# A change to a kernel

A Trainium2 kernel in raw Bass. Each change is traced through the code before it is run; then its result is given, and at the end why.

## The inputs

From the reference program:

~~~python
D_MODEL = 1024
BATCH = 1
SEQ = 256
DEPTH = 1
GRID_W = 64
CTX_LEN = 256
HEAD_DIM = 64
A_HEADS = 4
A_KV_HEADS = 2
A_WIDTH = A_HEADS * HEAD_DIM
A_KV_WIDTH = A_KV_HEADS * HEAD_DIM
HY_WIDTH = 256
HY_ORDER = 2
HY_IN = (HY_ORDER + 1) * HY_WIDTH
HY_BANDS = 16
HY_EMB_DIM = 1 + 2 * HY_BANDS
HY_HIDDEN = 64
HY_FILTER_CH = 2 * HY_ORDER * HY_WIDTH
HY_FAST_DECAY = 0.3
HY_SLOW_DECAY = 1.5
HY_TARGET = 1e-2
D_HEADS = 4
D_VALUE_DIM = 2 * HEAD_DIM
D_WIDTH = D_HEADS * D_VALUE_DIM
D_QK_WIDTH = D_HEADS * 2 * HEAD_DIM
MIX_WIDTH = A_WIDTH + HY_WIDTH + D_WIDTH
IN_SPLITS = (A_WIDTH, A_WIDTH + A_KV_WIDTH, A_WIDTH + 2 * A_KV_WIDTH, A_WIDTH + 2 * A_KV_WIDTH + HY_IN, A_WIDTH + 2 * A_KV_WIDTH + HY_IN + D_QK_WIDTH, A_WIDTH + 2 * A_KV_WIDTH + HY_IN + 2 * D_QK_WIDTH)
IN_WIDTH = A_WIDTH + 2 * A_KV_WIDTH + HY_IN + 2 * D_QK_WIDTH + D_WIDTH
D_FF = 2816
ROPE_THETA = 10000.0
Q_BLOCK = 128
EPS = 1e-6
DEPTH_2 = 2
HEAD_DIM_2 = D_MODEL // 16
SB_HEADS = 6
def setup_inputs(seed=0):
    out = dict(first_inputs(seed))
    for name, value in second_inputs(seed + 1).items():
        if name != "x":
            out[name + "_2"] = value
    return out
def setup_inputs(seed=0):
    import zlib
    import numpy as np
    out = dict(_drawn_inputs(seed))
    spreads = {}
    factors = {'norm1_g': 7.772,
     'norm2_g': 6.061,
     'qn_a': 8.0,
     'kn_a': 8.0,
     'qn_d': 8.0,
     'kn_d': 8.0,
     'lam_q1': 7.451,
     'lam_k1': 8.0,
     'lam_q2': 7.361,
     'lam_k2': 8.0,
     'hy_conv_b': 4.648,
     'hy_fb3': 5.408,
     'hy_freq': 8.0,
     'g_out': 6.52,
     'ffn_conv_b': 8.0,
     'sb_qn_g_2': 8.0,
     'sb_kn_g_2': 8.0,
     'ml_conv_b_2': 4.542,
     'ml_i_b_2': 64.0,
     'sg_vn_g_2': 64.0,
     'sg_b_2': 64.0,
     'out_g_2': 14.049,
     'norm2_g_2': 28.017}
    for name, (base, spread) in spreads.items():
        noise = np.random.default_rng([zlib.crc32(name.encode()), seed]).standard_normal(out[name].shape)
        drawn = base * np.exp(spread * noise) if base else spread * noise
        out[name] = jnp.asarray(drawn.astype(out[name].dtype))
    for name, factor in factors.items():
        out[name] = (out[name] * factor).astype(out[name].dtype)
    return out
~~~

## The kernel

This version passes the check below. Parts that the changes do not touch are left out, as marked.

~~~python
import math
from contextlib import ExitStack
import numpy as np
import concourse.bass as bass
from concourse import mybir
ALU = mybir.AluOpType
ACT = mybir.ActivationFunctionType
F32 = mybir.dt.float32
U32 = mybir.dt.uint32
AX = mybir.AxisListType
P = 128
D = 1024
KC = D // P
T = 256
# ... lines 15 to 24 left out
HY = 256
# ... lines 26 to 29 left out
LAYERS = 2
# ... lines 31 to 36 left out
PH = 8
NK = 128
TOPK = 16
EXPERTS = NK * NK
NSEL = PH * TOPK
WSLOTS = 3
WSIZE = 4096
ROW_TOKENS = 96
TD = T - ROW_TOKENS
GTOK = P // PH
RGROUPS = ROW_TOKENS // GTOK
ROWS = RGROUPS * TOPK
RING = 8
VALUE_LEAD = 8
XTILES = EXPERTS // P
XQ = XTILES // 4
# ... lines 53 to 59 stand in the diff
POOL_ROWS, SUM_LAG = 12, 9
DOTS_BEFORE, DOTS_NUM = 18, 4
EXP_AFTER, SELECT_AFTER = 20, 22
LOWER, UPPER = (0, 1, 2, 3), (4, 5, 6, 7)
# ... lines 64 to 68 left out
COUNTS = dict.fromkeys((
    "gate_in", "y2_done", "sbk_squared", "sbk_mean", "sbk_rooted", "sbk_ready",
    "ml_conv", "ml_exp", "gate_ln", "gate_lf", "gate_a", "m_ready", "ml_d", "ml_w", "ml_v", "expm", "sg_squared",
    "sg_v", "o_exp", "ws_masked", "best_sub", "best_exp", "gate_ready", "w_first"), 1)
COUNTS.update(dict.fromkeys(("sb_wexp", "sb_spm", "sb_w", "ml_d0", "ml_p"), 6))
# ... lines 74 to 80 stand in the diff
_at = 0
for _name, _n in [("bmod", 48), ("n1g", 8), ("n2g", 8), ("hcw", 18), ("hcb", 6), ("gout", 8),
                  ("fcw", 66), ("fcb", 22), ("fb1", 1), ("fb2", 1), ("freq", 1)]:
    C1[_name] = _at
# ... lines 85 to 95 left out
        self.full, self.free = full, free
# ... lines 97 to 104 left out
    def wait_full(self, eng, name):
        bank, n = self.where[name]
        eng.wait_ge(self.full[bank], n + 1)
    def wait_read(self, eng, name):
        bank, n = self.where[name]
        eng.wait_ge(self.free[bank], n + 1)
# ... lines 111 to 121 left out
def build(nc, ins, out):
    ctx = ExitStack()
    with ctx:
# ... lines 125 to 131 left out
        jobs = Jobs(psum_full, psum_free)
        XT = sb("XT", [P, KC, T])
        HT = sb("HT", [P, KC, T])
        arena = sb("arena", [P, ARENA])
        WR = arena[:, 0:WSLOTS * WSIZE].rearrange("p (n c) -> p n c", n=WSLOTS)
        SQF = arena[:, WSLOTS * WSIZE:MAIN]
# ... lines 138 to 140 left out
        def const(n):
            c_at[0] += n
            return KON[:, c_at[0] - n:c_at[0]]
        IDENT, ONES, NONES, LE, LT, NGE = (const(P) for _ in range(6))
        EROW = const(MLH * P)
        COS = const(TB * 32).rearrange("p (b d) -> p b d", b=TB)
        SIN = const(TB * 32).rearrange("p (b d) -> p b d", b=TB)
# ... lines 148 to 153 stand in the diff
        base = sb("base", [P, 1])
        a_at = [MAIN]
        def take(*shape):
            n = int(np.prod(shape))
            v = arena[:, a_at[0]:a_at[0] + n]
            a_at[0] += n
            assert a_at[0] <= ARENA, a_at[0]
            if len(shape) == 2:
                v = v.rearrange("p (a b) -> p a b", a=shape[0])
            if len(shape) == 3:
                v = v.rearrange("p (a b c) -> p a b c", a=shape[0], b=shape[1])
            return v
# ... lines 166 to 199 left out
        Y = view(cc_at, TB, D)
        QT = view(cc_at + 2048, 6, T)
        GAIN = view(kt_at, A_COLS)
        FW3 = view(pr_at, D)
        DECAY = view(pr_at + D, TB, HY)
        ABSH = view(kf_at, TB, 2, 512)
        UT = view(FH_at, 6, T)
        U = view(FH_at + 2048, TB, 768)
        AC = view(cc_at + 4096, 2, 512)
# ... lines 209 to 221 left out
        Y2 = take(TB, D)
# ... lines 223 to 225 left out
        WA = view(wa_at, XTILES, TD)
        QP = view(wa_at, 16, T)
        XG = view(wa_at + 16 * T, KC, T)
        a_at[0] = wa_at + 48 * TD
        SC = take(TB, 16 * NK)
        CAND = take(4, 256)
        SV = take(TB, 256)
        SI = take(TB, 256)
        SIF = take(TB, 256)
# ... lines 235 to 241 stand in the diff
        XNG = take(2, D)
        oh_at = a_at[0]
        OH = take(4, BATCH, P)
        SELT = take(3, T)
        YP = [view(oh_at, D), view(oh_at + D, D), XNG[:, 0, :], XNG[:, 1, :]]
        RC = small[:, 80:82]
        EG, GG, ACTV = (small[:, n * ROWS:(n + 1) * ROWS] for n in range(3))
# ... lines 249 to 254 left out
            "heads_rooted", "heads_ready", "score_max", "probs_mixed", "yf_ready", "y_squared", "y_mean",
            "y_rooted", "y_ready", "conv_a", "gelu_a", "gated")}
        LAYER_NAMES = (
            "columns_in", "layer_params_in", "keys_in", "gate_in", "sb_wexp", "y2_done", "l_squared", "l_added", "l_rooted",
# ... lines 259 to 265 stand in the diff
        now = [0]
        gathered = [sem(f"gathered{j}") for j in range(RING)]
        tick, out_written = sem("tick"), sem("out_written")
        def s(name):
            return S1[name] if name in S1 else S2[name]
        def since(name):
            return now[0] * COUNTS.get(name, 0)
# ... lines 273 to 278 left out
        ctx.enter_context(nc.allow_non_contiguous_dma("layouts"))
        block = ctx.enter_context(nc.Block())
        loads, first_tile = [], []
        ITEMS = [("A", b, h) for b in range(TB) for h in range(4)] + \
# ... lines 283 to 290 stand in the diff
            return SQF[:, 3072 + (t % 2) * 512:3584 + (t % 2) * 512] if t >= MODS_BEFORE_ATTENTION else \
                view(kt_at + A_COLS, 1024)[:, (t % 2) * 512:(t % 2 + 1) * 512]
        def item_parts(i):
            kind, b, h = ITEMS[i]
# ... lines 295 to 297 left out
        def mixes_before(i):
            return sum(ITEMS[n][0] == "D" for n in range(i))
        def bc(ap, *shape):
            return ap.broadcast_to(list(shape))
# ... lines 302 to 304 left out
        PAIRS = TB * PH
        @block.tensor
        def _(pe):
# ... lines 308 to 310 left out
            def begin(name, banks=range(8)):
                bank = banks[turn.get(tuple(banks), 0) % len(banks)]
                turn[tuple(banks)] = turn.get(tuple(banks), 0) + 1
                jobs.place(name, bank)
                n = jobs.where[name][1]
                if n:
                    pe.wait_ge(psum_free[bank], n)
                return psum[bank]
            def end(mm, name):
                mm.then_inc(psum_full[jobs.where[name][0]], 1)
                while used_up:
                    used_up.pop()["last"] = (psum_full[jobs.where[name][0]], jobs.where[name][1] + 1)
            def weights(src, width):
                n = len(loads)
                if callable(src):
                    src = src(now[0])
                tile = {"src": src, "width": width, "n": n, "last": None}
# ... lines 328 to 332 left out
            def mm(o, a, b, start, stop):
                return pe.matmul(o, a, b, start=start, stop=stop, skip_group_check=True)
# ... lines 335 to 375 left out
            def transposes(name, parts, rows=P, banks=range(8)):
                ps = begin(name, banks)
                for j, part in enumerate(parts):
                    last = pe.transpose(ps[0:rows, j * P:(j + 1) * P], part, IDENT)
                end(last, name)
# ... lines 381 to 617 left out
            for layer in range(LAYERS):
# ... lines 619 to 737 left out
                pe.wait_ge(s("y2_ready"), since("y2_ready") + 1)
# ... lines 739 to 746 left out
                for g in range(4):
                    if g == 2:
                        pe.wait_ge(s("y2_ready"), since("y2_ready") + 2)
# ... lines 750 to 754 left out
                for g in range(4):
                    if g % 2 == 1:
                        used_up.append(out_tiles[g // 2][0])
                    close_job(f"lo{g}", out_tiles[g // 2][1], HT, [g % 2 * 256, g % 2 * 256 + P], range(4))
                pe.wait_ge(s("keys_in"), since("keys_in") + 16)
                def sub_scores(t, b):
                    jobs.wait_read(pe, f"pq{2 * t + 1}")
                    name = f"sc{b}{t}"
                    ps = begin(name)
# ... lines 764 to 766 left out
                    end(last, name)
# ... lines 768 to 783 left out
                pe.wait_ge(s("l_normed"), since("l_normed") + 4)
                def expert_scores(q):
                    tile, w = weights(lambda layer: ins["peer_ut_2"][bass.ds(layer * (XQ * P) + q * P, P), :], WSIZE)
                    w = w.rearrange("p (k n) -> p k n", k=KC)
                    for a in range(2):
                        if a == 1:
                            used_up.append(tile)
                        ps = begin(f"u{2 * q + a}", LOWER)
                        for x in range(2):
                            c = (2 * a + x) * P
                            for k in range(KC):
# ... lines 795 to 804 stand in the diff
                        own = slice(b * NSEL, (b + 1) * NSEL)
                        transposes(f"sel{b}", [x[:, own] for x in (BI, BJ, GATE)], banks=UPPER)
                def gate_tiles(n):
                    pe.wait_ge(s("onehot"), since("onehot") + n + 1)
                    if n >= len(UPPER):
                        pe.wait_ge(s("g_stored"), since("g_stored") + n - len(UPPER) + 1)
                    ps = begin(f"g{n}", UPPER)
                    for x in range(BATCH):
                        last = mm(ps[:, x * P:(x + 1) * P], OH[:, 2 * (n % 2) + 1, x, :], OH[:, 2 * (n % 2), x, :], True, True)
                    end(last, f"g{n}")
                def expert_values(q):
# ... lines 816 to 818 left out
                    for a in range(4):
# ... lines 820 to 822 left out
                        for m in range(KC):
                            last = mm(psum[4 + m // 2][:, (m % 2) * T:(m % 2) * T + TD], w[:, a, m * P:(m + 1) * P],
                                      WA[:, i, :], i == 0 and m % 2 == 0, False)
                    last.then_inc(s("v_used"), 1)
                    tile["last"] = (s("v_used"), since("v_used") + q + 1)
                def row_values(g):
                    pe.wait_ge(s("yp_ready"), since("yp_ready") + g + 1)
                    for m in range(KC):
                        c = (m % 2) * T + TD + g * GTOK
                        last = mm(psum[4 + m // 2][:, c:c + GTOK], YP[g % 4][:, m * P:(m + 1) * P], SELG,
                                  False, g == RGROUPS - 1)
                        if g == RGROUPS - 1 and m % 2 == 1:
# ... lines 835 to 843 stand in the diff
                for n, bank in enumerate(UPPER):
                    jobs.place(f"y{n}", bank)
                    pe.wait_ge(psum_free[bank], jobs.where[f"y{n}"][1])
                due = [(g + 1) * XQ // RGROUPS + 2 for g in range(RGROUPS - 1)]
                for q in range(XQ):
                    expert_values(q)
                    if q in due:
                        row_values(due.index(q))
                row_values(RGROUPS - 1)
# ... lines 853 to 857 left out
        def _(act):
# ... lines 859 to 864 left out
            def copy_out(name, dst, src):
                jobs.wait_full(act, name)
                act.activation(dst, src, ACT.Copy).then_inc(psum_free[jobs.where[name][0]], 1)
            def bank(name):
                return psum[jobs.where[name][0]]
            def free(name):
                return psum_free[jobs.where[name][0]]
            act.wait_ge(s("params_in"), 32)
            act.activation(CE[:, :, :], CS[:, :, :], ACT.Exp, scale=-1.0).then_inc(s("silu_exp"), 1)
            def modulation_row(t):
# ... lines 875 to 877 left out
                act.activation(mod_rows(t), bank(f"modr{t}")[:, :], ACT.Copy).then_inc(free(f"modr{t}"), 1)
# ... lines 879 to 940 left out
            for g in range(3):
                jobs.wait_full(act, f"ut{g}")
                act.activation(U[:, :, g * 256:(g + 1) * 256],
                               bank(f"ut{g}")[:, :].rearrange("p (b c) -> p b c", b=TB),
                               ACT.Copy).then_inc(free(f"ut{g}"), 1)
# ... lines 946 to 984 left out
            act.activation(y_squares[:, :, 512:D], Y[:, :, 512:D], ACT.Square).then_inc(s("y_squared"), 1)
# ... lines 986 to 1000 left out
            for layer in range(LAYERS):
# ... lines 1002 to 1079 left out
                root("y2_rooted", y2_stats[:, :, SBH:16], lambda: act.wait_ge(s("y2_mean"), since("y2_mean") + 1))
# ... lines 1081 to 1089 left out
                act.activation(y2_stats[:, :, 0:SBH], y2_stats[:, :, 0:SBH], ACT.Sqrt).then_inc(s("y2_rooted"), 1)
# ... lines 1091 to 1102 left out
                for t in range(4):
                    for j in range(2):
                        m = 2 * t + j
                        copy_out(f"pq{m}", QP[:, 2 * m:2 * m + 2, :],
# ... lines 1107 to 1113 left out
                def row_activations(g):
                    act.wait_ge(s("row_summed"), since("row_summed") + POOL_ROWS)
                    act.wait_ge(s("rows_used"), since("rows_used") + (g + 1) * TOPK - POOL_ROWS)
                    own = ACTV[:, g * TOPK:(g + 1) * TOPK]
                    act.activation(own, own, ACT.Gelu_apprx_tanh).then_inc(s("row_acts"), 1)
                def expert_activations(m):
                    ps = bank(f"u{m}")[:, 0:2 * TD].rearrange("p (i t) -> p i t", i=2)
# ... lines 1121 to 1124 left out
                    if done < TD:
                        last = act.activation(WA[:, 2 * m:2 * m + 2, done:TD], ps[:, :, done:TD],
                                              ACT.Gelu_apprx_tanh)
                    last.then_inc(s("acts_in") if done else free(f"u{m}"), 1)
                def gate_onehots(n):
                    act.wait_ge(s("onehot_raw"), since("onehot_raw") + n + 1)
                    for x in range(BATCH):
                        at = n * BATCH + x
                        rows = OH[:, 2 * (n % 2), x, :]
                        last = act.activation(rows, rows, ACT.Copy, scale=SELT[:, 2, at:at + 1])
                    last.then_inc(s("onehot"), 1)
                def gates_out(n):
                    jobs.wait_full(act, f"g{n}")
                    i = 2 * pairs_before(n)
                    act.activation(
# ... lines 1140 to 1154 stand in the diff
                        act.wait_ge(s("best_sub"), since("best_sub") + 1)
                        act.activation(GATE, GATE, ACT.Exp).then_inc(s("best_exp"), 1)
                    if m == SELECT_AFTER + 1:
                        for b in range(TB):
                            copy_out(f"sel{b}", SELT[:, :, b * P:(b + 1) * P],
# ... lines 1160 to 1162 left out
                        act.wait_ge(s("gate_moved"), layer * 32 + 16)
# ... lines 1164 to 1167 left out
                for g in range(RGROUPS):
                    row_activations(g)
                act.wait_ge(s("row_acts"), since("row_acts") + RGROUPS)
            for g in range(4):
                copy_out(f"xo{g}", Y2[:, :, g * 256:(g + 1) * 256],
                         bank(f"xo{g}")[:, :].rearrange("p (b c) -> p b c", b=TB))
        @block.vector
        def _(dve):
            begin_block()
            steps = Steps(dve, steps_dve)
            def bank(name):
                return psum[jobs.where[name][0]]
            def free(name):
                return psum_free[jobs.where[name][0]]
            def reading(name):
                jobs.wait_full(dve, name)
                return bank(name)
# ... lines 1185 to 1188 left out
            def mean_square(name, slot):
                ps = reading(name)
                dve.tensor_scalar(rstd[:, slot, :], ps[:, 0:T], 1.0 / D, EPS, ALU.mult, ALU.add
# ... lines 1192 to 1199 left out
            def lambda_dots():
# ... lines 1201 to 1203 left out
                dve.tensor_reduce(lam[:, 0:2], HTMP[:, 0:2, 0:HD], AX.X, ALU.add).then_inc(s("lam_dots"), 1)
# ... lines 1205 to 1390 left out
            def gate_tokens(order):
                for b in range(TB):
                    name = f"yi{order}{b}"
                    ps = reading(name)
                    dst = U[:, b, 0:HY] if order == 0 else Y[:, b, 256:512]
# ... lines 1396 to 1402 left out
            for i in range(len(ITEMS) + 1):
# ... lines 1404 to 1418 left out
                if i == 10:
# ... lines 1420 to 1423 left out
                    dve.sem_inc(s("y_done"), 1)
# ... lines 1425 to 1435 left out
            dve.sem_inc(s("y_done"), 1)
# ... lines 1437 to 1458 left out
            def conv_gate(f):
# ... lines 1460 to 1462 left out
                for j in range(2):
                    c = 2 * f + j
                    a, src = AC[:, f % 2, j * T:(j + 1) * T], ps[:, j * T:(j + 1) * T]
# ... lines 1466 to 1474 left out
                dve.sem_inc(s("conv_a"), 1)
            def gate(f):
# ... lines 1477 to 1481 left out
                dve.sem_inc(free(f"fv{f}"), 1)
# ... lines 1483 to 1501 left out
            for layer in range(LAYERS):
# ... lines 1503 to 1510 left out
                def inverse_columns(n):
# ... lines 1512 to 1515 left out
                    dve.sem_inc(s("column_ready"), 1)
# ... lines 1517 to 1526 left out
                for c in range(6):
                    name = f"mq{c}"
                    src = SQF[:, 2048 + c % 2 * T:2048 + (c % 2 + 1) * T]
                    dve.tensor_tensor(src, reading(name)[:, 0:T], rstd[:, 0, :], ALU.mult).then_inc(free(name), 1)
# ... lines 1531 to 1541 left out
                dve.sem_inc(s("ml_conv"), 1)
# ... lines 1543 to 1559 left out
                dve.tensor_copy(BC, ps[:, 0:12].rearrange("p (b h) -> p b h", b=TB)).then_inc(free("bc"), 1)
                jobs.wait_read(dve, "bc")
# ... lines 1562 to 1586 left out
                dve.sem_inc(s("ml_d"), 1)
# ... lines 1588 to 1647 left out
                dve.sem_inc(s("y2_done"), 1)
# ... lines 1649 to 1670 left out
                def normalise(part):
                    steps(dve.reciprocal(st[:, :, part], st[:, :, part]))
                    dve.tensor_tensor(y[:, :, part, :], y[:, :, part, :],
                                      bc(st[:, :, part].unsqueeze(3), P, TB, part.stop - part.start, HD),
                                      ALU.mult).then_inc(s("y2_ready"), 1)
                dve.wait_ge(s("y2_rooted"), since("y2_rooted") + 1)
# ... lines 1677 to 1681 left out
                dve.wait_ge(s("y2_rooted"), since("y2_rooted") + 2)
# ... lines 1683 to 1694 left out
                for g in range(4):
                    dve.tensor_tensor(HT[:, 2 * g:2 * g + 2, :], XG[:, 2 * g:2 * g + 2, :],
                                      bc(rstd[:, 0, :].unsqueeze(1), P, 2, T), ALU.mult
                                      ).then_inc(s("l_normed"), 1)
# ... lines 1699 to 1717 left out
                def choose(b, t):
                    jobs.wait_read(dve, f"sc{b}{t}")
                    top16([(SC[:, b, n * NK:(n + 1) * NK], SV[:, b, n * TOPK:(n + 1) * TOPK],
                            SI[:, b, n * TOPK:(n + 1) * TOPK]) for n in range(4 * t, 4 * t + 4)])
                    wide = (P, 2, TOPK, TOPK)
                    at = b * NSEL + t * 2 * TOPK
                    own, subs = slice(at, at + 2 * TOPK), slice(t * 4 * TOPK, (t + 1) * 4 * TOPK)
                    h0 = 2 * (t % 2)
                    sv, sif = (x[:, b, subs].rearrange("p (h c k) -> p h c k", c=2, k=TOPK) for x in (SV, SIF))
                    steps.later(dve.tensor_copy(SIF[:, b, subs], SI[:, b, subs].bitcast(U32)))
                    steps(dve.tensor_tensor(
                        CAND[:, h0:h0 + 2, :].rearrange("p h (a b) -> p h a b", a=TOPK),
                        bc(sv[:, :, 0, :].unsqueeze(3), *wide), bc(sv[:, :, 1, :].unsqueeze(2), *wide), ALU.add))
                    top16([(CAND[:, h0 + h, :], BV[:, at + h * TOPK:at + (h + 1) * TOPK],
                            BP[:, at + h * TOPK:at + (h + 1) * TOPK]) for h in range(2)])
                    ranks, numbers = (BA[:, own], BB[:, own]), (BI[:, own], BJ[:, own])
                    steps.later(dve.tensor_scalar(ranks[0].bitcast(U32), BP[:, own].bitcast(U32), 4, None,
                                                  ALU.logical_shift_right))
                    steps(dve.tensor_scalar(ranks[1].bitcast(U32), BP[:, own].bitcast(U32), 15, None,
                                            ALU.bitwise_and))
                    steps.later(dve.tensor_copy(ranks[0], ranks[0].bitcast(U32)))
                    steps(dve.tensor_copy(ranks[1], ranks[1].bitcast(U32)))
                    eqs, prods = ([x[:, 2 * n:2 * n + 2, :].rearrange("p h (k a) -> p h k a", k=TOPK)
                                   for n in range(2)] for x in (EQ, PROD))
                    found = [steps.later(dve.tensor_tensor(
                        eq, bc(rank.rearrange("p (h k) -> p h k", k=TOPK).unsqueeze(3), *wide),
                        bc(IOTA[:, 0:TOPK].unsqueeze(1).unsqueeze(1), *wide), ALU.is_equal)) for eq, rank in zip(eqs, ranks)]
                    picked = []
                    for half in range(2):
                        steps.wait(found[half])
                        picked.append(steps.later(dve.tensor_tensor(
                            prods[half], eqs[half], bc(sif[:, :, half, :].unsqueeze(2), *wide), ALU.mult)))
                    for half in range(2):
                        steps.wait(picked[half])
                        done = steps.later(dve.tensor_reduce(
                            numbers[half].rearrange("p (h k) -> p h k", k=TOPK), prods[half], AX.X, ALU.add))
                    steps.wait(done)
# ... lines 1755 to 1767 stand in the diff
                                                 accum_out=ACTV[:, n:n + 1]).then_inc(s("rows_used"), 1)
                def onehots(n):
                    if n >= 2:
                        jobs.wait_full(dve, f"g{n - 2}")
                    at = n * BATCH
                    dve.tensor_tensor(OH[:, 2 * (n % 2):2 * (n % 2) + 2, :, :],
                                      bc(SELT[:, 0:2, at:at + BATCH].unsqueeze(3), P, 2, BATCH, P),
                                      bc(IOTA.unsqueeze(1).unsqueeze(1), P, 2, BATCH, P), ALU.is_equal
                                      ).then_inc(s("onehot_raw"), 1)
                def gate_first(n):
# ... lines 1778 to 1783 left out
                    ps = reading(f"g{n}")
# ... lines 1785 to 1788 left out
                def gate_second(m):
# ... lines 1790 to 1792 left out
                    ps = reading(f"u{m}")[:, 0:2 * TD].rearrange("p (i t) -> p i t", i=2)
                    w = WA[:, 2 * m:2 * m + 2, 0:done]
                    dve.tensor_tensor(w, ps[:, :, 0:done], w, ALU.mult).then_inc(free(f"u{m}"), 1)
                def row_sums(first, count):
                    for n in range(first, first + count):
                        g, m = n // TOPK, ROWS + n
                        j = m % RING
                        y, w = YP[g % 4], ACTV[:, n:n + 1]
                        if n % TOPK == 0 and g >= 4:
                            dve.wait_ge(s("yp_used"), since("yp_used") + g - 3)
                        dve.wait_ge(gathered[j], layer * slot_uses(j) + (m // RING + 1) * 16)
                        if n % TOPK == 0:
                            dve.tensor_scalar(y, GR[j], w, None, ALU.mult).then_inc(s("rows_used"), 1)
                        else:
                            dve.scalar_tensor_tensor(y, GR[j], w, y, ALU.mult, ALU.add).then_inc(s("rows_used"), 1)
# ... lines 1808 to 1816 stand in the diff
                dve.tensor_tensor(gt, bv, bc(bv[:, :, 0:1], P, PAIRS, TOPK), ALU.subtract
                                  ).then_inc(s("best_sub"), 1)
                steps(dve.tensor_scalar(base[:, :], base[:, :], float(EXPERTS), None, ALU.add))
                row_dots(POOL_ROWS, 2)
                dve.wait_ge(s("best_exp"), since("best_exp") + 1)
                steps(dve.tensor_reduce(BP[:, 0:PAIRS], gt, AX.X, ALU.add))
                steps(dve.reciprocal(BP[:, 0:PAIRS], BP[:, 0:PAIRS]))
                dve.tensor_tensor(gt, gt, bc(BP[:, 0:PAIRS].unsqueeze(2), P, PAIRS, TOPK), ALU.mult
                                  ).then_inc(s("gate_ready"), 1)
                row_dots(POOL_ROWS + 2, DOTS_BEFORE - POOL_ROWS - 2)
# ... lines 1827 to 1831 left out
                for m in range(FIRST_GATED, PAIRS_U):
                    if gated_before(m):
                        gate_second(m)
                    for n in range(gated_before(m), gated_before(m + 1)):
# ... lines 1836 to 1838 left out
                        if n == GBATCHES - 1:
                            for last in range(GBATCHES - 4, GBATCHES):
                                jobs.wait_read(dve, f"g{last}")
                            dve.sem_inc(s("w_first"), 1)
                    upto = min(ROWS, DOTS_BEFORE + (m + 1 - FIRST_GATED) * DOTS_NUM // 2)
                    row_dots(dots, upto - dots)
                    dots = upto
                row_dots(dots, ROWS - dots)
                dve.wait_ge(s("gate_moved"), layer * 32 + 32)
                for g in range(RGROUPS):
                    own = slice(g * TOPK, (g + 1) * TOPK)
                    dve.wait_ge(s("row_acts"), since("row_acts") + g + 1)
                    steps(dve.tensor_tensor(ACTV[:, own], ACTV[:, own], GG[:, own], ALU.mult))
                    row_sums(g * TOPK, TOPK)
                for g in range(4):
                    ps = reading(f"y{g}")
# ... lines 1855 to 1860 left out
        @block.gpsimd
        def _(pool):
            begin_block()
            def slot_uses(j):
# ... lines 1865 to 1881 stand in the diff
                        n = m % ROWS
                        j = m % RING
                        if RING <= m < RING + POOL_ROWS:
                            pool.wait_ge(s("row_summed"), since("row_summed") + m - RING + 1)
                        elif m >= RING:
# ... lines 1887 to 1894 stand in the diff
                def add_squares(n):
                    two = SQ[:, 0, 0:2, :]
                    for g in (1, 2, 3):
                        pool.wait_ge(s("l_squared"), since("l_squared") + 4 * n + g + 1)
                        if g > 1:
                            pool.wait_ge(s("l_added"), since("l_added") + 3 * n + g - 1)
                        pool.tensor_tensor(two, two, SQ[:, 0, 2 * g:2 * g + 2, :], ALU.add
# ... lines 1902 to 1919 stand in the diff
                    pool.wait_ge(gathered[j], layer * slot_uses(j) + (n // RING + 1) * 16)
# ... lines 1921 to 1927 stand in the diff
                    if n >= 2:
                        gathers("peer_u_2", RING + n - 2, 1)
# ... lines 1930 to 1938 stand in the diff
        def _(sp):
            begin_block()
            def load(dst, src, name):
                sp.dma_start(dst, src).then_inc(s(name), 16)
            def stream(tile, before, src):
# ... lines 1944 to 1946 left out
                dst = WR[:, n % WSLOTS, 0:tile["width"]]
                if len(src.shape) == 3:
                    dst = dst.rearrange("p (a d) -> p a d", a=src.shape[1])
                sp.dma_start(dst, src).then_inc(weights_in[n % WSLOTS], 16)
            load(CS[:, :, :], ins["c"], "params_in")
            load(CP[:, :], ins["cols_1"], "params_in")
            for n, tile in enumerate(loads):
                stream(tile, loads[n - WSLOTS], tile["src"])
# ... lines 1955 to 1985 left out
            rows = out.rearrange("a (b p) d -> p (a b) d", p=P)
            for g in range(4):
                jobs.wait_read(sp, f"xo{g}")
                sp.dma_start(rows[:, :, g * 256:(g + 1) * 256], Y2[:, :, g * 256:(g + 1) * 256]
                             ).then_inc(out_written, 16)
            sp.wait_ge(out_written, 64)
def _tiles(w, width):
    k, n = w.shape
    return np.ascontiguousarray(w.reshape(k // P, P, n // width, width).transpose(2, 1, 0, 3)).reshape(
        n // width, P, (k // P) * width)
def _strip(w, cuts):
    return np.concatenate([_tiles(w[:, a:a + n], n)[0] for a, n in cuts], axis=1)
def _columns(v):
    v = np.asarray(v)
    return np.ascontiguousarray(v.reshape(-1, P).T)
def _pad(v):
    return np.concatenate([v.reshape(-1, 1), np.zeros((P - v.size, 1), v.dtype)])
def _constants():
    f = np.float32
    i = np.arange(P)
    le = (i[:, None] <= i[None, :]).astype(f)
    lt = (i[:, None] < i[None, :]).astype(f)
    nge = -(i[:, None] >= i[None, :]).astype(f)
    erow = np.zeros((P, MLH, P), f)
    for h in range(MLH):
        erow[h, h] = 1.0
    n_freq = HD // 4
    inv = (10000.0 ** (-np.arange(n_freq, dtype=f) / f(n_freq))).astype(f)
# ... lines 2014 to 2019 stand in the diff
    pos = t.astype(np.float64)
    tt = (pos / (T - 1))[:, None]
    w = 2.0 * math.pi * pos[:, None] / T
    bands = np.linspace(1e-4, 15, 16)
# ... lines 2024 to 2030 stand in the diff
    split = lambda m: m.reshape(TB, P, T).transpose(1, 0, 2)
    dft = np.stack([split(np.cos(th)), split(np.sin(th)), split(np.cos(th).T / T), split(np.sin(th).T / T)],
                   axis=1).astype(f)
    return consts, np.ascontiguousarray(decay), np.ascontiguousarray(dft)
def kernel(**inputs):
    import concourse.bacc as bacc
    from concourse.bass_utils import run_bass_kernel_spmd
    a = {k: np.asarray(v) for k, v in inputs.items()}
    cat = np.concatenate
    consts, decay, dft = _constants()
    channel = lambda x: np.ascontiguousarray(x[0].T.reshape(KC, P, T).transpose(1, 0, 2))
    w_in = a["w_in"][0]
    w_in = cat([w_in[:, 0:256], w_in[:, 1280:1792], w_in[:, 256:384], w_in[:, 1792:2304], w_in[:, 384:512],
                w_in[:, 2304:2816], w_in[:, 512:1280]], axis=1)
    w_up = a["w_up"][0]
    w_up = cat([w_up[:, 0:FF].reshape(D, FC // 2, 256), w_up[:, FF:].reshape(D, FC // 2, 256)], axis=2)
    w_down = a["w_down"][0].reshape(FC // 2, 2, P, D).transpose(0, 2, 1, 3).reshape(FC // 2, P, 2 * D)
    rep = lambda v, n: np.tile(v[0], n)
    gains = cat([rep(a["qn_a"], 4), rep(a["qn_d"], 8), rep(a["kn_a"], 2), rep(a["kn_d"], 8)])
    rows = cat([a["lam_q1"][0], a["lam_k1"][0], a["lam_q2"][0], a["lam_k2"][0], a["hy_bias"][0].reshape(-1)])
    every = lambda v: np.ascontiguousarray(np.broadcast_to(v, (P, v.shape[-1])))
    cols_1 = cat([_columns(a["b_mod"][0]), _columns(a["norm1_g"][0]), _columns(a["norm2_g"][0]),
                  _columns(a["hy_conv_w"][0]), _columns(a["hy_conv_b"][0]), _columns(a["g_out"][0]),
                  _columns(a["ffn_conv_w"][0]), _columns(a["ffn_conv_b"][0]),
                  _pad(a["hy_fb1"][0]), _pad(a["hy_fb2"][0]), _pad(a["hy_freq"][0])], axis=1)
    w2 = a["w_in_2"]
    w2 = cat([w2[:, :, 0:1152], w2[:, :, 1920:3212], w2[:, :, 1152:1920]], axis=2)
    cuts = Z_TILES + [(Z_COLS, 384), (Z_COLS + 384, 384)]
    cols_2 = [cat([_columns(a["norm1_g_2"][l]), _columns(a["norm2_g_2"][l]), _columns(a["ml_conv_w_2"][l]),
# ... lines 2060 to 2062 left out
                  axis=1) for l in range(LAYERS)]
    both = lambda f: np.ascontiguousarray(cat([f(l) for l in range(LAYERS)], axis=0))
    wide = lambda w: _strip(w, [(c, 512) for c in range(0, w.shape[1], 512)])
    arrays = {
        "x": channel(a["x"]), "ctx": channel(a["ctx"]),
        "c": np.ascontiguousarray(np.stack([a["c"][0], a["c_ctx"]]).reshape(2, KC, P).transpose(2, 1, 0)),
# ... lines 2069 to 2093 left out
~~~

## The check

Each version is built for the chip and then run in the instruction-level simulator with its race detector on. The run must end, and the outputs must be finite and agree with the reference within bounds. A version can fail by a data race, a semaphore race, a deadlock, NaN or inf, wrong values, a read of memory that it has not written, or a refusal by the build. The simulator fills memory that was never written with NaN and refuses most reads of bytes that still belong to an earlier tile. The race detector takes semaphore waits and drains, with what follows from them, as order. Queue order serves between TensorE's matmuls and transposes, except in the row-tile case below; on another engine it does not order a compute instruction's write after an earlier compute instruction's read, whatever the distance. It also counts as data races, when nothing orders them, two engines on one PSUM bank and 32-partition quadrant, reads included; two matmuls from different row tiles of one tiling mode into one bank and quadrant; and two Pool instructions in which different Q7 cores both read or both write the same 16 partitions, the cores being counted from each operand's start partition. A wait on an engine's compute instruction covers its earlier compute instructions. Most reads of SBUF or PSUM bytes last written under another tensor's name are refused, padding included.

## Change 1, to the kernel above

~~~diff
--- before.py
+++ after.py
@@ -53,7 +53,7 @@
 HALF = XTILES // 2
 BATCH = 4
 GBATCHES = TD // BATCH
-ARENA = 46204
+ARENA = 46196
 MAIN = WSLOTS * WSIZE + 4096
 PAIRS_U = XTILES // 2
 FIRST_GATED = 24
@@ -74,7 +74,7 @@
 COUNTS.update(dict.fromkeys(("l_rooted", "ml_ready", "y2_squared", "y2_mean", "y2_rooted", "y2_ready"), 2))
 COUNTS.update(dict.fromkeys(("onehot_raw", "onehot", "g_stored"), GBATCHES))
 COUNTS.update(columns_in=16, layer_params_in=16, keys_in=16, l_squared=8, l_added=6, l_normed=4, x_weighted=KC, z_weighted=KC, mq_scaled=6, column_ready=2, l_inverse=2, sb_exp=3,
-              idx_ready=4, row_product=POOL_ROWS, row_summed=POOL_ROWS, v_used=XQ, row_acts=RGROUPS,
+              idx_ready=4, idx_picked=1, chooser=1, replicated=RGROUPS, xng_ready=2 * RGROUPS, row_product=POOL_ROWS, row_summed=POOL_ROWS, v_used=XQ, row_acts=RGROUPS,
               acts_in=sum(gated_before(m) > 0 for m in range(PAIRS_U)), yp_ready=RGROUPS, yp_used=RGROUPS - 1,
               rows_used=2 * ROWS - POOL_ROWS)
 C1 = {}
@@ -148,6 +148,7 @@
         IOTA = const(P)
         SELG = const(GTOK)
         PAIR = const(2)
+        OWN = const(PH)
         ZT = const(T)
         rstd = sb("rstd", [P, 2, T])
         small = sb("small", [P, 3 * ROWS])
@@ -235,7 +236,9 @@
         EQ = take(4, 256)
         PROD = take(4, 256)
         BA, BB, BP, BV, BI, BJ, GATE, EIDX = (take(TB * NSEL) for _ in range(8))
-        XNS = take(D)
+        XR = take(KC, P)
+        PICK = PROD.rearrange('p a b -> p (a b)')[:, 0:RGROUPS * NSEL]
+        CHOOSE = take(RGROUPS, P)
         assert a_at[0] <= wa_at + XTILES * TD
         a_at[0] = wa_at + XTILES * TD
         GR = [SQF[:, n * D:(n + 1) * D] for n in range(4)] + [take(D) for _ in range(RING - 4)]
@@ -259,7 +262,7 @@
             "l_normed", "x_weighted", "l_inverse", "column_ready", "z_weighted", "mq_scaled", "sbk_squared", "sbk_mean", "sbk_rooted", "sbk_ready", "sb_exp", "sb_spm", "sb_w",
             "ml_conv", "ml_exp", "ml_ready", "gate_ln", "gate_lf", "gate_a", "m_ready", "ml_d0", "ml_d",
             "ml_w", "ml_p", "ml_v", "expm", "sg_squared", "sg_v", "o_exp", "ws_masked", "y2_squared", "y2_mean",
-            "y2_rooted", "y2_ready", "best_sub", "best_exp", "idx_ready", "row_product", "row_summed", "rows_moved", "onehot_raw", "idx_moved", "gate_ready", "gate_moved",
+            "y2_rooted", "y2_ready", "best_sub", "best_exp", "idx_ready", "row_product", "row_summed", "xng_ready", "onehot_raw", "idx_picked", "chooser", "replicated", "gate_ready", "gate_moved",
             "onehot", "g_stored", "w_first", "acts_in", "v_used", "row_acts", "yp_ready",
             "yp_used", "rows_used")
         S2 = {n: sem(n) for n in LAYER_NAMES}
@@ -283,8 +286,9 @@
                 [("D", b, h) for b in range(TB) for h in range(4)]
         LF = GA[:, 0:2, 0:MLH]
         GATE_A = GA[:, 2:4, 0:MLH]
-        bounce = nc.dram_tensor("bounce", (2, ROW_TOKENS, NSEL), F32).ap()
-        row_tokens = nc.dram_tensor("row_tokens", (ROW_TOKENS, D), F32).ap()
+        bounce = nc.dram_tensor("bounce", (ROW_TOKENS, NSEL), F32).ap()
+        IDX_AFTER = 5
+        SPREAD_AFTER = [0, 1, 27, 34, 42, 50]
         QA = view(one_end, TB * 2, 2 * HD)
         STAT = view(one_end + 512, 4, 24)
         def mod_rows(t):
@@ -795,10 +799,27 @@
                                 last = mm(ps[:, x * TD:(x + 1) * TD], w[:, k, c:c + P], HT[:, k, 0:TD],
                                           k == 0, k == KC - 1)
                         end(last, f"u{2 * q + a}")
+                        if 2 * q + a in SPREAD_AFTER:
+                            spread_rows(SPREAD_AFTER.index(2 * q + a))
+                        if 2 * q + a == IDX_AFTER:
+                            row_indices()
                         if 2 * q + a == SELECT_AFTER:
                             selections()
                         for n in range(gated_before(2 * q + a), gated_before(2 * q + a + 1)):
                             gate_tiles(n)
+                def spread_rows(g):
+                    pe.wait_ge(s("replicated"), since("replicated") + g + 1)
+                    for half in range(2):
+                        transposes(f"xn{g}{half}", [XR[:, 4 * half + j, :] for j in range(4)], banks=UPPER)
+                def row_indices():
+                    pe.wait_ge(s("idx_ready"), since("idx_ready") + 4)
+                    pe.wait_ge(s("chooser"), since("chooser") + 1)
+                    for half in range(2):
+                        ps = begin(f"ix{half}", UPPER)
+                        for j in range(RGROUPS // 2):
+                            last = mm(ps[:, j * NSEL:(j + 1) * NSEL],
+                                      CHOOSE[:, half * RGROUPS // 2 + j, :], EIDX[:, NSEL:2 * NSEL], True, True)
+                        end(last, f"ix{half}")
                 def selections():
                     pe.wait_ge(s("gate_ready"), since("gate_ready") + 1)
                     for b in range(TB):
@@ -835,9 +856,6 @@
                             end(last, f"y{m // 2}")
                     if g < RGROUPS - 1:
                         last.then_inc(s("yp_used"), 1)
-                for half in range(2):
-                    transposes(f"xn{half}", [HT[:, 4 * half + j, TD:T] for j in range(4)], rows=ROW_TOKENS,
-                               banks=UPPER)
                 for q in range(XQ):
                     expert_scores(q)
                 pe.wait_ge(s("w_first"), since("w_first") + 1)
@@ -1140,15 +1158,29 @@
                         WA[:, i:XTILES, n * BATCH:(n + 1) * BATCH].rearrange("p i t -> p t i"),
                         bank(f"g{n}")[:, :].rearrange("p (x i) -> p x i", x=BATCH)[:, :, i:XTILES], ACT.Copy
                         ).then_inc(s("g_stored"), 1)
-                for half in range(2):
-                    copy_out(f"xn{half}", XNS[0:ROW_TOKENS, half * 512:(half + 1) * 512],
-                             bank(f"xn{half}")[0:ROW_TOKENS, :])
+                def replicate(g):
+                    own = HT[:, :, TD + g * GTOK:TD + (g + 1) * GTOK]
+                    act.activation(XR.rearrange("p c (t h) -> p c t h", h=PH), bc(own.unsqueeze(3), P, KC, GTOK, PH),
+                                   ACT.Copy).then_inc(s("replicated"), 1)
+                act.wait_ge(s("l_normed"), since("l_normed") + 4)
+                replicate(0)
+                def rows_spread(g):
+                    if g >= 2:
+                        act.wait_ge(s("rows_used"), since("rows_used") + (g - 1) * TOPK - POOL_ROWS)
+                    for half in range(2):
+                        jobs.wait_full(act, f"xn{g}{half}")
+                        act.activation(XNG[:, g % 2, half * 512:(half + 1) * 512], bank(f"xn{g}{half}")[:, :],
+                                       ACT.Copy).then_inc(s("xng_ready"), 1)
                 def row_sum(n):
                     act.wait_ge(s("row_product"), since("row_product") + n + 1)
                     act.activation(GR[n % RING], GR[n % RING], ACT.Copy, accum_out=ACTV[:, n:n + 1]
                                    ).then_inc(s("row_summed"), 1)
                 for m in range(PAIRS_U):
                     expert_activations(m)
+                    if m in SPREAD_AFTER:
+                        rows_spread(SPREAD_AFTER.index(m))
+                    if m + 1 in SPREAD_AFTER:
+                        replicate(SPREAD_AFTER.index(m + 1))
                     if 0 <= m - SUM_LAG < POOL_ROWS:
                         row_sum(m - SUM_LAG)
                     if m == EXP_AFTER:
@@ -1755,13 +1787,13 @@
                     if b == 1:
                         steps(dve.scalar_tensor_tensor(BA[:, own], BI[:, own], float(NK), BJ[:, own],
                                                        ALU.mult, ALU.add))
-                        steps(dve.tensor_scalar(BA[:, own], BA[:, own], base[:, 0:1], None, ALU.add))
-                        dve.tensor_copy(EIDX[:, own].bitcast(U32), BA[:, own]).then_inc(s("idx_ready"), 1)
+                        dve.tensor_scalar(EIDX[:, own], BA[:, own], base[:, 0:1], None, ALU.add
+                                          ).then_inc(s("idx_ready"), 1)
                 def row_dots(first, count):
                     for n in range(first, first + count):
                         g, j = n // TOPK, n % RING
                         if n % TOPK == 0 or n == POOL_ROWS:
-                            dve.wait_ge(s("rows_moved"), layer * (16 + RGROUPS * 16) + 16 + max(g + 1, 2) * 16)
+                            dve.wait_ge(s("xng_ready"), since("xng_ready") + 2 * (g + 1))
                         dve.wait_ge(gathered[j], layer * slot_uses(j) + (n // RING + 1) * 16)
                         dve.tensor_tensor_reduce(out=GR[j], in0=GR[j], in1=XNG[:, g % 2, :], scale=1.0,
                                                  scalar=0.0, op0=ALU.mult, op1=ALU.add,
@@ -1808,9 +1840,25 @@
                         dve.wait_ge(s("rows_used"), since("rows_used") + m + 1 - POOL_ROWS)
                         if n % TOPK == TOPK - 1:
                             dve.sem_inc(s("yp_ready"), 1)
+                def pick_indices():
+                    for half in range(2):
+                        ps = reading(f"ix{half}")
+                        n = RGROUPS // 2 * NSEL
+                        dve.tensor_tensor(
+                            PICK[:, half * n:(half + 1) * n].rearrange("p (g h k) -> p g h k", h=PH, k=TOPK),
+                            ps[:, 0:n].rearrange("p (g h k) -> p g h k", h=PH, k=TOPK),
+                            bc(OWN.unsqueeze(1).unsqueeze(3), P, RGROUPS // 2, PH, TOPK), ALU.mult
+                            ).then_inc(free(f"ix{half}"), 1)
+                    for half in range(2):
+                        jobs.wait_read(dve, f"ix{half}")
+                    steps(dve.tensor_reduce(ACTV.rearrange("p (g k) -> p g k", k=TOPK),
+                                            PICK.rearrange("p (g h k) -> p g k h", h=PH, k=TOPK), AX.X, ALU.add))
+                    dve.tensor_copy(EG.bitcast(U32), ACTV).then_inc(s("idx_picked"), 1)
                 for t in range(4):
                     choose(1, t)
-                for t in range(4):
+                choose(0, 0)
+                pick_indices()
+                for t in range(1, 4):
                     choose(0, t)
                 bv = BV.rearrange("p (h k) -> p h k", k=TOPK)
                 gt = GATE.rearrange("p (h k) -> p h k", k=TOPK)
@@ -1865,17 +1913,14 @@
                 return len(range(j, 2 * ROWS, RING)) * 16
             for layer in range(LAYERS):
                 begin_layer(layer)
-                def move_out(n, src, name):
-                    pool.dma_start(bounce[n], src[P - ROW_TOKENS:P, NSEL:2 * NSEL]).then_inc(s(name), 16)
-                def move_in(n, dst, name):
+                def move_out(src, name):
+                    pool.dma_start(bounce, src[P - ROW_TOKENS:P, NSEL:2 * NSEL]).then_inc(s(name), 16)
+                def move_in(dst, name):
                     pool.wait_ge(s(name), layer * 32 + 16)
                     pool.sem_inc(tick, 1)
                     pool.dma_start(dst.rearrange("p (g k) -> p g k", k=TOPK),
-                                   bounce[n].rearrange("(g t) (h k) -> (t h) g k", t=GTOK, k=TOPK)
+                                   bounce.rearrange("(g t) (h k) -> (t h) g k", t=GTOK, k=TOPK)
                                    ).then_inc(s(name), 16)
-                def spread_rows(g):
-                    pool.dma_start(XNG[:, g % 2, :], bc(row_tokens[g * GTOK:(g + 1) * GTOK, :].unsqueeze(1),
-                                                        GTOK, PH, D)).then_inc(s("rows_moved"), 16)
                 def gathers(table, first, count):
                     rows = ins[table].rearrange("l e d -> (l e) d")
                     for m in range(first, first + count):
@@ -1887,8 +1932,6 @@
                             pool.wait_ge(s("rows_used"), since("rows_used") + m - RING - POOL_ROWS + 1)
                         if m >= ROWS + VALUE_LEAD:
                             pool.wait_ge(s("v_used"), since("v_used") + (m - ROWS - VALUE_LEAD) // (ROWS // XQ) + 1)
-                        if m < ROWS and m % TOPK == RING - 1 and TOPK < m < (RGROUPS - 1) * TOPK:
-                            spread_rows(m // TOPK + 1)
                         pool.indirect_dma_start(
                             out=GR[j], out_offset=None, in_=rows, in_offset=bass.IndirectOffsetOnAxis(
                                 ap=EG[:, n:n + 1].bitcast(U32), axis=0)).then_inc(gathered[j], 16)
@@ -1902,18 +1945,11 @@
                                            ).then_inc(s("l_added"), 1)
                 add_squares(0)
                 add_squares(1)
-                for half in range(2):
-                    jobs.wait_read(pool, f"xn{half}")
-                pool.dma_start(row_tokens, XNS[0:ROW_TOKENS, :]).then_inc(s("rows_moved"), 16)
-                pool.wait_ge(s("rows_moved"), layer * (16 + RGROUPS * 16) + 16)
-                pool.sem_inc(tick, 1)
-                spread_rows(0)
-                spread_rows(1)
                 jobs.wait_read(pool, "sc03")
-                pool.wait_ge(s("idx_ready"), since("idx_ready") + 4)
-                move_out(0, EIDX, "idx_moved")
-                move_in(0, EG, "idx_moved")
-                pool.wait_ge(s("idx_moved"), layer * 32 + 32)
+                pool.tensor_copy(CHOOSE.rearrange("p g (t h) -> p (g t) h", h=PH),
+                                 bc(IDENT[:, P - ROW_TOKENS:P].unsqueeze(2), P, ROW_TOKENS, PH)
+                                 ).then_inc(s("chooser"), 1)
+                pool.wait_ge(s("idx_picked"), since("idx_picked") + 1)
                 pool.sem_inc(tick, 1)
                 def row_product(n):
                     j = n % RING
@@ -1921,7 +1957,7 @@
                     pool.sem_inc(tick, 1)
                     pool.tensor_tensor(GR[j], GR[j], XNG[:, 0, :], ALU.mult).then_inc(s("row_product"), 1)
                 gathers("peer_u_2", 0, RING)
-                pool.wait_ge(s("rows_moved"), layer * (16 + RGROUPS * 16) + 48)
+                pool.wait_ge(s("xng_ready"), since("xng_ready") + 2)
                 pool.sem_inc(tick, 1)
                 for n in range(POOL_ROWS):
                     row_product(n)
@@ -1930,9 +1966,9 @@
                 at = RING + POOL_ROWS
                 gathers("peer_u_2", at - 2, 2)
                 pool.wait_ge(s("gate_ready"), since("gate_ready") + 1)
-                move_out(1, GATE, "gate_moved")
+                move_out(GATE, "gate_moved")
                 gathers("peer_u_2", at, 6)
-                move_in(1, GG, "gate_moved")
+                move_in(GG, "gate_moved")
                 gathers("peer_u_2", at + 6, ROWS - at - 6)
                 gathers("peer_v_2", ROWS, ROWS)
         @block.sync
@@ -2014,6 +2050,7 @@
     t = np.arange(T)
     ang = np.concatenate([(t // 64).astype(f)[:, None] * inv, (t % 64).astype(f)[:, None] * inv], axis=1)
     rope = [x.reshape(TB, P, 32).transpose(1, 0, 2).reshape(P, TB * 32) for x in (np.cos(ang), np.sin(ang))]
+    own = (i[:, None] % PH == np.arange(PH)[None, :]).astype(f)
     pair = (i[:, None] % 32 == np.arange(2)[None, :]).astype(f)
     iota = np.broadcast_to(np.arange(P, dtype=f), (P, P))
     selg = (i[:, None] // PH == np.arange(GTOK)[None, :]).astype(f)
@@ -2024,7 +2061,7 @@
     z = np.concatenate([tt, np.cos(bands * w), -np.sin(bands * w)], axis=1).T
     zt = np.concatenate([z, np.zeros((P - z.shape[0], T))])
     consts = np.concatenate([np.eye(P), np.ones((P, P)), -np.ones((P, P)), le, lt, nge, erow.reshape(P, -1),
-                             *rope, iota, selg, pair, zt], axis=1).astype(f)
+                             *rope, iota, selg, pair, own, zt], axis=1).astype(f)
     deltas = np.linspace(math.log(1e-2) / 1.5, math.log(1e-2) / 0.3, HY)
     decay = np.exp(-tt * np.abs(deltas)).astype(f).reshape(TB, P, HY).transpose(1, 0, 2)
     th = math.pi * (2 * t[None, :] + 1) * t[:, None] / (2 * T)
~~~

### Trace

**1. The hunks, in order.**
- `ARENA` falls from 46204 to 46196. `OWN = const(PH)` takes 8 floats, and `own` is added to `consts` between `pair` and `zt`.
- `COUNTS` and `LAYER_NAMES` gain `idx_picked`, `chooser`, `replicated` (6) and `xng_ready` (12). `rows_moved` and `idx_moved` go.
- `XNS` (1024 floats) becomes `XR` (8x128), `PICK` (768 floats, a view of `PROD`) and `CHOOSE` (6x128).
- `bounce` loses a dimension and `row_tokens` goes. `IDX_AFTER = 5` and `SPREAD_AFTER = [0, 1, 27, 34, 42, 50]` come.
- PE gains `spread_rows` (jobs `xn{g}{half}`, UPPER banks) and `row_indices` (jobs `ix0`, `ix1`, UPPER). The old `xn` transposes go.
- ACT gains `replicate` (HT to XR) and `rows_spread` (PSUM to XNG).
- DVE writes float `EIDX`, waits on `xng_ready`, and gains `pick_indices`, placed after `choose(0, 0)`.
- Pool builds `CHOOSE`, waits on `idx_picked`, and loses the row-token DMAs.

**2. Constants and space.** `OWN` is declared after `PAIR` and before `ZT`, and `pair, own, zt` are concatenated in that order. The arena gives up the 8 floats the constant takes. From `a_at = wa_at + 7680`: SC 4096 gives 11776, CAND 12800, SV/SI/SIF 14336, EQ 15360, PROD 16384, eight 256-float buffers 18432, XR 19456, CHOOSE 20224. The limit is 128*160 = 20480, so the assert holds. The whole-arena peak needs `wa_at`, which is left out.

**3. Index path.** Pool writes `CHOOSE[p, (g t), h] = IDENT[p, 32 + 16g + t]`. The matmul against `EIDX[:, 128:256]` gives output partition `t*8 + h` the indices of token partition 32+16g+t. Columns per half: 3*128 = 384 floats, 1536 bytes, one bank. `half * RGROUPS // 2 + j` is 0..2, then 3..5. `OWN` keeps h = p % 8, and the reduction over h leaves `(g, k)`. The read of EIDX waits for `idx_ready` 4, that of CHOOSE for `chooser`.

`PICK` overlays PROD. The products of `choose(0, 0)` are finished at its `steps.wait(done)`, and the reduction that reads PICK is under `steps`, so `choose(0, 1)` may overwrite it. `EG` is written before `idx_picked`, which Pool awaits before gathering. PSUM is read by DVE only. This path closes.

**4. XNG path.** `replicate` puts 16 tokens by 8 copies into each XR chunk, and the transposes give `[(t h), d]`, the layout the dots need. Group 0 sets `xng_ready` to 2 and group 5 to 12, matching `2 * (g + 1)`. Is a slot overwritten too soon? Group 2 at m=27 waits for `rows_used` 4, which is rows 12..15. Pool's rows 0..11 were already awaited by ACT in `row_sum` by m=20. Group 5 waits for 64-12 = 52, so rows through 63 are done. Closed by `act.wait_ge(s("rows_used"), ...)`.

**5. Deadlock.** DVE reaches row count 18+2(m-23) after m. Rows 32, 48 and 64 are complete at m=30, 38 and 46, ahead of the waits at 34, 42 and 50. Row 32 is attempted at m=31 and needs the group supplied at m=27. PE at u5 waits on `choose(1, 3)`, which needs no expert score. No cycle appears.

**6. Reuse of UPPER banks.** Gate jobs have two readers: `g_stored` counts the ACT read, and DVE reads the bank in `gate_first`. The `n - 3` wait assumed four consecutive g jobs on four banks. With two xn jobs inserted, the occupant before `g{n}` can be `g{n-2}`. Is its ACT read ordered? The waits on `replicated` and `onehot` cover earlier ACT instructions, but the placing of `gates_out` in the loop is left out. This stays open.

**7. XR lifetime against WA.** Does anything else own XR's bytes while it is in use? `WA = view(wa_at, XTILES, TD)` covers offsets 0..20479 from `wa_at`. XR is at 18432..19455. WA tile 116 starts at 18560 and tile 120 ends at 19359, so tiles 116..120 lie wholly inside XR and tiles 115 and 121 partly.

The old XNS used the same bytes, but `pool.dma_start(row_tokens, XNS[...])` emptied it before the first gathers. XR is refilled before spread steps 27, 34, 42 and 50, at m=26, 33, 41 and 49.

**8. Who writes WA tiles 116..120 in that span?** `expert_activations(m)` reaches them only at m=58..60. `gates_out(n)`, however, writes
`WA[:, i:XTILES, n * BATCH:(n + 1) * BATCH]`
with `i = 2 * pairs_before(n)`. The slice runs to tile 127 for each batch, so a batch stored before expert pair 58 includes tiles 116..120. Batch 0 takes tokens 0..3, for instance offsets 18560..18563, inside XR.

Such gates must survive until `gate_second(m)` multiplies `WA[:, 2m:2m+2, 0:done]` by the scores, m=58..60 for these tiles. `FIRST_GATED` is 24 and 40 batches are spread over the pairs from there. The exact `gated_before` is left out, but a schedule with none before m=49 would contradict the purpose of the printed loop from 24.

**9. Values.** `replicate(3)`, (4) or (5) writes all 1024 floats of XR, destroying gates already stored there. `gate_second` would then multiply scores by token activations. Conversely, a gate stored between a replication and its transposes corrupts XNG. Values are wrong even under strict queue order.

**10. Ordering.** At m=26 the ACT loop does `replicate(2)`, and the remaining per-pair work follows it. PE reads XR only after u27 and `replicated`. An ACT `gates_out` issued after `replicate(2)` and before the `wait_full` on `xn2*` has no wait on those reads. Its prerequisite is `jobs.wait_full(act, f"g{n}")` for a gate job PE issued before the transposes. That gives no order after them, so ACT's strided WA write and PE's XR read overlap unordered.

The same pair arises at 33/34, 41/42 and 49/50. Recent `gates_out` writes and the next `replicate` write, both on ACT, also share bytes. The Trainium skill's PSUM page calls ACT's queue strict FIFO, but the check takes waits, not queue order, as order off TensorE. The loop lines holding the `gates_out` call are left out, so its exact position is not certain.

**11. CHOOSE, briefly.** It sits on tiles 121.6..126.4. Its only readers are the ix matmuls after u5, long before `selections` at 22, and the `idx_picked` chain follows them. It is dead before gates arrive. The first two XR uses, after u0 and u1, are safe for the same reason.

**12. Weighing.** The fault is the late use of XR on top of WA's stored gates. The detector would meet unordered accesses to the same SBUF bytes during the run, around pair 26 or 33 of layer 0, before any output is compared. Wrong values are the consequence if the detector lets every pair through. The open bank question in step 6 ranks below this and points to the same class. Forecast: failure by a data race, with wrong values second.

Verdict before the run: it fails with a data race (chance of passing: 6 in 100).

### Result

The version deadlocked.

~~~text
DeadlockException: Deadlock detected!
simulate(): machine quiescent with 43 timeline(s) still parked — deadlock:
  core 0 I-11525: parked on SemWait { wait: SyncWait { sync_type: semaphore, id: 106, ant_name: Some("psum_full6"), wait_mode: sem_ge_imm, wait_value: Some(34), wait_reg: None }, receive_overhead_ns: 7 }
  core 0 I-14568: parked on SemWait { wait: SyncWait { sync_type: semaphore, id: 207, ant_name: Some("idx_picked"), wait_mode: sem_ge_imm, wait_value: Some(1), wait_reg: None }, receive_overhead_ns: 8 }
  core 0 I-16516: parked on SemWait { wait: SyncWait { sync_type: semaphore, id: 103, ant_name: Some("psum_full3"), wait_mode: sem_ge_imm, wait_value: Some(35), wait_reg: None }, receive_overhead_ns: 0 }
  core 0 I-2359: parked on SemWait { wait: SyncWait { sync_type: semaphore, id: 114, ant_name: Some("psum_free6"), wait_mode: sem_ge_imm, wait_value: Some(33), wait_reg: None }, receive_overhead_ns: 29 }
[cut]
~~~

## Trying a fix

The cut message parks PE on `psum_free6` at 33 and another timeline on `psum_full6` at 34: the job that PE is about to begin on bank 6. Likely that is `ix0`, read by `pick_indices`, since Pool still awaits `idx_picked` at 1. `ix0` comes four UPPER jobs after `xn00`, hence on the same bank. `rows_spread` raises only `xng_ready` after its copy, never `psum_free`, so bank 6 stays at 32. The wait on `psum_full3` at 35 is likely the sync engine's, on a later score job. Both halves of all groups need the free increment, then `xng_ready` once it has arrived. The hidden fault of steps 7 to 10 is mended as well: `XR` lies on stored gates in `WA`. The XNG slot about to be filled can hold the copies, provided its `rows_used` wait moves into `replicate`.

~~~diff
--- before.py
+++ after.py
@@ -237,5 +237,4 @@
         PROD = take(4, 256)
         BA, BB, BP, BV, BI, BJ, GATE, EIDX = (take(TB * NSEL) for _ in range(8))
-        XR = take(KC, P)
         PICK = PROD.rearrange('p a b -> p (a b)')[:, 0:RGROUPS * NSEL]
         CHOOSE = take(RGROUPS, P)
@@ -811,5 +810,6 @@
                     pe.wait_ge(s("replicated"), since("replicated") + g + 1)
                     for half in range(2):
-                        transposes(f"xn{g}{half}", [XR[:, 4 * half + j, :] for j in range(4)], banks=UPPER)
+                        transposes(f"xn{g}{half}", [XNG[:, g % 2, (4 * half + j) * P:(4 * half + j + 1) * P]
+                                                    for j in range(4)], banks=UPPER)
                 def row_indices():
                     pe.wait_ge(s("idx_ready"), since("idx_ready") + 4)
@@ -1160,16 +1160,19 @@
                         ).then_inc(s("g_stored"), 1)
                 def replicate(g):
+                    if g >= 2:
+                        act.wait_ge(s("rows_used"), since("rows_used") + (g - 1) * TOPK - POOL_ROWS)
                     own = HT[:, :, TD + g * GTOK:TD + (g + 1) * GTOK]
-                    act.activation(XR.rearrange("p c (t h) -> p c t h", h=PH), bc(own.unsqueeze(3), P, KC, GTOK, PH),
+                    act.activation(XNG[:, g % 2, :].rearrange("p (c t h) -> p c t h", c=KC, h=PH),
+                                   bc(own.unsqueeze(3), P, KC, GTOK, PH),
                                    ACT.Copy).then_inc(s("replicated"), 1)
                 act.wait_ge(s("l_normed"), since("l_normed") + 4)
                 replicate(0)
                 def rows_spread(g):
-                    if g >= 2:
-                        act.wait_ge(s("rows_used"), since("rows_used") + (g - 1) * TOPK - POOL_ROWS)
                     for half in range(2):
                         jobs.wait_full(act, f"xn{g}{half}")
                         act.activation(XNG[:, g % 2, half * 512:(half + 1) * 512], bank(f"xn{g}{half}")[:, :],
-                                       ACT.Copy).then_inc(s("xng_ready"), 1)
+                                       ACT.Copy).then_inc(free(f"xn{g}{half}"), 1)
+                        jobs.wait_read(act, f"xn{g}{half}")
+                        act.sem_inc(s("xng_ready"), 1)
                 def row_sum(n):
                     act.wait_ge(s("row_product"), since("row_product") + n + 1)
~~~

Every `xn` job now frees its bank, and `xng_ready` still rises by 12 a layer. Each half's copy overwrites only the 512 columns that its own transposes have read. The earlier `rows_used` waits fall at pairs 26, 33, 41 and 49, while DVE completes the needed rows by 46 at the latest, so no cycle should form. Dropping `XR` frees arena space. Risks remain in unseen overlays of XNG before the loop and in bank reuse among the gate jobs. Chance of passing: 72 in 100.

The patched version passed the check.

The run confirms that freed `xn` banks end the deadlock; the patched version was not run on a chip. Cured, but the `XR` hunks had no run alone. Given up: ACT waits for each copy to finish, and the XNG slot is claimed a pair earlier; `wait_read` in `row_dots` and on Pool should order the reads too. "frees arena space" misleads: `a_at[0] = wa_at + XTILES * TD` follows, so the total stays. Bank 6 for `ix0` rests on left-out lines.

## Why change 1 failed

The rule comes from the code: a PSUM job's last reader must free its bank, because `begin` places a job as number `n` and then runs `pe.wait_ge(psum_free[bank], n)`. Before the change `copy_out(f"xn{half}", ...)` did so: it ends in `.then_inc(psum_free[jobs.where[name][0]], 1)`. The count can never be met, so a chip would hang as well; the Trainium skill's page on debugging hangs lists unsatisfiable semaphore waits as a cause (not run).

The trace in hindsight. Step 5 went wrong: "No cycle appears" rested on `rows_used` counts and `choose(1, 3)`. A missing increment needs no cycle. Step 3's "This path closes" was false as well: it did not check the wait on `psum_free` inside `begin(f"ix{half}", UPPER)`, which is where the index path stops. Step 4 checked the `xng_ready` totals and the slot reuse but never asked who frees the `xn` banks. Step 6 came to UPPER reuse yet tested only the order of the gate reads. Counting four `xn` jobs on four banks before `ix0` gives the stop after u5 in layer 0.

Step 12's ranking therefore fails: the run never reached pair 26. The overlap of `XR` with `WA` tiles 116 to 120 in steps 7 and 8 recounts correctly, but no run showed that race. The patched version lacks it, since `replicate` there writes `XNG`, which lies beyond `wa_at + XTILES * TD`. The bank order in step 6 raised no fault in the passing run, though the printed lines alone do not settle it.

To carry over. When a change adds a PSUM job or rewrites its read-out, check that each job's last reader still increments the bank's free count, and follow the banks to the first job that reuses one.
